# A change to a kernel

A Trainium2 kernel in Tile. Each change is traced through the code before it is run; then its result is given, and at the end why.

## The inputs

From the reference program:

~~~python
D_MODEL = 1024
BATCH = 1
SEQ = 512
DEPTH = 1
N_META = 16
D_FF = 2816
EPS = 1e-6
FOURIER_GROUPS = 8
FOURIER_GROUP_DIM = 64
D_FOURIER = FOURIER_GROUPS * FOURIER_GROUP_DIM
D_SCONV = 512
SCONV_WIDTH = 3
DN_HEADS = 4
DN_HEAD_DIM = 128
D_DN = DN_HEADS * DN_HEAD_DIM
DN_CONV_WIDTH = 3
CHUNK = 64
N_BRANCH = 3
PROJ_SIZES = (D_FOURIER, 3 * D_SCONV, 3 * D_DN, D_DN, 2 * DN_HEADS, 2 * DN_HEADS, N_BRANCH * D_MODEL)
D_IN_PROJ = D_FOURIER + 3 * D_SCONV + 3 * D_DN + D_DN + 4 * DN_HEADS + N_BRANCH * D_MODEL
kernel_name = "hybrid_fourier_shortconv_gdn_encoder"
_drawn_inputs = setup_inputs
def setup_inputs(seed: int = 0) -> dict:
    key = jax.random.key(seed)
    ks = jax.random.split(key, 20)
    f32 = jnp.float32
    def dense(k, shape, fan_in):
        return jax.random.normal(k, shape, f32) * fan_in ** -0.5
    x = jax.random.normal(ks[0], (BATCH, SEQ, D_MODEL), f32)
    meta_tokens = jax.random.normal(ks[1], (N_META, D_MODEL), f32)
    norm_gains = 1.0 + 0.05 * jax.random.normal(ks[2], (DEPTH, 6, D_MODEL), f32)
    ffn1_wi = dense(ks[3], (DEPTH, D_MODEL, 2 * D_FF), D_MODEL)
    ffn1_wo = dense(ks[4], (DEPTH, D_FF, D_MODEL), D_FF)
    ffn2_wi = dense(ks[5], (DEPTH, D_MODEL, 2 * D_FF), D_MODEL)
    ffn2_wo = dense(ks[6], (DEPTH, D_FF, D_MODEL), D_FF)
    w_in = dense(ks[7], (DEPTH, D_MODEL, D_IN_PROJ), D_MODEL)
    sconv_w = dense(ks[8], (DEPTH, SCONV_WIDTH, D_SCONV), SCONV_WIDTH)
    dn_conv_w = dense(ks[9], (DEPTH, DN_CONV_WIDTH, 3 * D_DN), DN_CONV_WIDTH)
    dn_A_log = jnp.log(jax.random.uniform(ks[10], (DEPTH, 2, DN_HEADS), f32, 1.0, 16.0))
    dt = jnp.exp(jax.random.uniform(ks[11], (DEPTH, 2, DN_HEADS), f32,
                                    math.log(1e-3), math.log(1e-1)))
    dn_dt_bias = dt + jnp.log(-jnp.expm1(-dt))
    dn_norm = 1.0 + 0.05 * jax.random.normal(ks[12], (DEPTH, DN_HEAD_DIM), f32)
    w_fourier = dense(ks[13], (DEPTH, D_FOURIER, D_MODEL), D_FOURIER)
    w_sconv_out = dense(ks[14], (DEPTH, D_SCONV, D_MODEL), D_SCONV)
    w_dn_out = dense(ks[15], (DEPTH, D_DN, D_MODEL), D_DN)
    w_out = dense(ks[16], (DEPTH, D_MODEL, D_MODEL), D_MODEL)
    return {"x": x, "meta_tokens": meta_tokens, "norm_gains": norm_gains,
            "ffn1_wi": ffn1_wi, "ffn1_wo": ffn1_wo, "ffn2_wi": ffn2_wi, "ffn2_wo": ffn2_wo,
            "w_in": w_in, "sconv_w": sconv_w, "dn_conv_w": dn_conv_w, "dn_A_log": dn_A_log,
            "dn_dt_bias": dn_dt_bias, "dn_norm": dn_norm, "w_fourier": w_fourier,
            "w_sconv_out": w_sconv_out, "w_dn_out": w_dn_out, "w_out": w_out}
def setup_inputs(seed=0):
    import zlib
    import numpy as np
    out = dict(_drawn_inputs(seed))
    spreads = {}
    factors = {'dn_norm': 3.975}
    for name, (base, spread) in spreads.items():
        noise = np.random.default_rng([zlib.crc32(name.encode()), seed]).standard_normal(out[name].shape)
        drawn = base * np.exp(spread * noise) if base else spread * noise
        out[name] = __import__('jax').numpy.asarray(drawn.astype(out[name].dtype))
    for name, factor in factors.items():
        out[name] = (out[name] * factor).astype(out[name].dtype)
    return out
~~~

## The kernel

This version passes the check below. Parts that the changes do not touch are left out, as marked.

~~~python
import math
from contextlib import ExitStack
import numpy as np
import concourse.bass as bass
import concourse.tile as tile
from concourse import bass_utils, mybir
F32 = mybir.dt.float32
F32R = mybir.dt.float32r
I32 = mybir.dt.int32
AF = mybir.ActivationFunctionType
ALU = mybir.AluOpType
PSUM = bass.MemoryType.PSUM
DRAM = bass.MemoryType.DRAM
P = 128
NM = 16
S = 512
L = S + NM
D = 1024
FF = 2816
KD = D // P
KF = FF // P
HN = L // 2
NH = 4
EPS = 1e-6
OUT = (P, KD * S)
WARM = 9
AHEAD = 150
XW = 5.0
KW = 9.0
QW = 12.0
AB = 3.0
KB = 5
SB0 = 4
SB1 = 5
FIN = 10.0
FV = 4.0
KN = 13.0
SC = 1.8
ZW = 14.0
# ... lines 40 to 45 left out
FW = 8.0
NFOLD = L // 2 + 1
NTAB = 266
_C = {}
# ... lines 50 to 55 left out
NCONST = _o
def constants():
    c = np.zeros((P, NCONST), np.float32)
    def put(n, a):
        o, w = _C[n]
        c[:, o:o + w] = a
    i = np.arange(P)
    same = (i[:, None] // 64) == (i[None, :] // 64)
# ... lines 64 to 84 left out
    live = (n < NFOLD)[:, None]
# ... lines 86 to 88 left out
    def __init__(self, a, m, b, joined):
        self.u = slice(a, b)
        self.halves = (slice(a, m), slice(m, b))
        self.joined = joined
ALLC = Cols(0, HN, L, False)
NEAR = Cols(NM - 4, HN + 6, L, False)
REAL = Cols(NM, NM + S // 2, L, True)
class Out:
    def __init__(self, full, half):
        self.full, self.half = full, half
class Tensor:
    def __init__(self, nc):
        self.e, self.at = nc.tensor, 0.0
    def matmul(self, out, lhsT, rhs, **kw):
        n = 1
        for d in rhs.shape[1:]:
            n *= d
        m = 1
        for d in lhsT.shape[1:]:
            m *= d
        if rhs.dtype == F32R:
            self.at += max(0.107, n / 2400 + 0.0025)
        else:
            self.at += 4 * max(0.0535 * m / P, n / 2400)
        return self.e.matmul(out, lhsT, rhs, **kw)
    def transpose(self, *a):
        self.at += 0.109
        return self.e.transpose(*a)
class K:
    def __init__(self, tc, A, ctx):
        self.tc, self.nc, self.A = tc, tc.nc, A
        self.n = 0
        self.sides = []
        self.T = Tensor(tc.nc)
        e = ctx.enter_context
        self.cp = e(tc.tile_pool(name="cp", bufs=1))
        self.xp = e(tc.tile_pool(name="xp", bufs=1))
        self.wp = e(tc.tile_pool(name="wp", bufs=3))
        self.tp = e(tc.tile_pool(name="tp", bufs=1))
        self.pb = e(tc.tile_pool(name="pb", bufs=4, space=PSUM))
        self.pd = e(tc.tile_pool(name="pd", bufs=4, space=PSUM))
    def uid(self, s):
        self.n += 1
        return f"{s}_{self.n}"
    def t(self, pool, tag, shape, dt=F32, bufs=None):
        kw = {} if bufs is None else {"bufs": bufs}
        return pool.tile(shape, dt, tag=tag, name=self.uid(tag), **kw)
    def big(self):
        return self.t(self.pb, "pb", [P, 512])
    def dnp(self):
        return self.t(self.pd, "pd", [P, 512])
    def c(self, n):
        o, w = _C[n]
        return self.const[:, o:o + w]
    def xtile(self, dt=F32R):
        return self.t(self.xp, "x", [P, KD, L], dt, 2)
    def htile(self):
        return self.t(self.xp, "h", [P, KD, L])
    def ytile(self, shape=None, dt=F32):
        return self.t(self.xp, "y", shape or [P, KD, HN], dt, 2)
    def small(self):
        return self.t(self.tp, "s", [P, HN], F32, 2)
    def side(self, gen, wait):
        self.sides.append([self.T.at + wait, gen])
    def tick(self):
        for s in list(self.sides):
            if s[0] <= self.T.at:
                w = next(s[1], None)
                if w is None:
                    self.sides.remove(s)
                else:
                    s[0] = self.T.at + w
    def drain_to(self, name):
        while any(g.__name__ == name for _, g in self.sides):
            self.T.at = max(self.T.at, min(s[0] for s in self.sides))
            self.tick()
    def drain(self):
        while self.sides:
            self.T.at = max(self.T.at, min(s[0] for s in self.sides))
            self.tick()
    def load(self, src, nk=KD):
        nc = self.nc
        with self.tc.high_priority(AHEAD):
            st = self.t(self.wp, "ws", [P, KD, P], F32, 2)
            h = self.t(self.wp, "wh", [P, KD, P], F32R)
            l = self.t(self.wp, "wl", [P, KD, P], F32R)
            nc.sync.dma_start(st[:, :nk], src)
            nc.scalar.copy(h[:, :nk], st[:, :nk])
            nc.vector.tensor_tensor(l[:, :nk], st[:, :nk], h[:, :nk].bitcast(F32), op=ALU.subtract)
        return h, l
    def split(self, h, l, src):
        self.nc.scalar.copy(h, src)
        self.nc.vector.tensor_tensor(l, src, h.bitcast(F32), op=ALU.subtract)
    def mm(self, views, w, x, wk, xk, start, stop):
        (h, l), (xh, xl) = w, x
        for i, (a, b) in enumerate(((h, xh), (h, xl), (l, xh))):
            for p, c in views:
                self.T.matmul(p, a[:, wk], b[:, xk, c], start=start and i == 0, stop=stop and i == 2)
    def outs(self, C, new=None):
        new = new or self.big
        if C.joined:
            b = new()
            w = S // 2
            return Out([(b, C.u)], [(b[:, i * w:(i + 1) * w], C.halves[i]) for i in range(2)])
        v = [(new()[:, :c.stop - c.start], c) for c in C.halves]
        return Out(v, v)
    def unit(self, src, x, C, nk=KD, new=None):
        w, o = self.load(src, nk), self.outs(C, new)
        for k in range(nk):
            if k:
                self.tick()
            self.mm(o.full, w, x, k, k, k == 0, k == nk - 1)
        return o
    def stat(self, parts):
        nc, T = self.nc, self.T
        w = parts[0][0].shape[1]
        n = -(-w // P)
        q = w // n
        m = n * len(parts)
        b = self.dnp()
        for i, (acc, _) in enumerate(parts):
            for j in range(n):
                T.matmul(b[:q, i * n + j:i * n + j + 1], acc[:, j * q:(j + 1) * q], self.ones[:, :1], start=True, stop=True)
        rt = self.t(self.tp, "rt", [P, 8])
        self.root(b[:q, :m], rt[:q, :m])
        yield 1.5
        for i, (_, dst) in enumerate(parts):
            b = self.dnp()
            for j in range(n):
                T.matmul(b[:, j * q:(j + 1) * q], rt[:q, i * n + j:i * n + j + 1].to_broadcast([q, P]), self.ident[:q, :q],
                         start=True, stop=True)
            nc.scalar.copy(dst, b[:, :w])
    def root(self, ps, dst):
        self.nc.scalar.activation(dst, ps, AF.Sqrt, bias=self.eps[:ps.shape[0]])
        self.nc.vector.reciprocal(dst, dst)
    def xstat(self, C, hT, rx):
        V, ACT = self.nc.vector, self.nc.scalar
        W = C.halves[0].stop - C.halves[0].start
# ... lines 227 to 235 left out
        def gen():
            for acc, dst in parts:
                ps = self.dnp()[:, :W]
                self.T.matmul(ps, self.ones, acc, start=True, stop=True)
                self.root(ps, dst)
            yield 0.0
        self.side(gen(), XW)
    def start_y(self, C):
        W = C.halves[0].stop - C.halves[0].start
        y = [self.ytile() for _ in range(2)]
        acc = [self.t(self.tp, "acc", [P, HN], F32, 2)[:, :W] for _ in range(2)]
        return y, acc
    def evict_y(self, ya, m, ps, gain=None, table=KD - 2):
        y, acc = ya
        ACT, V = self.nc.scalar, self.nc.vector
        for i, p in ps:
            w = acc[i].shape[1]
            if gain is None:
                ACT.copy(y[i][:, m, :w], p)
            else:
                ACT.activation(y[i][:, m, :w], p, AF.Copy, scale=self.gains[:, gain, m:m + 1])
            if m == 0:
                ACT.activation(acc[i], p, AF.Square)
            else:
                sq = self.t(self.tp, "sy", [P, HN], F32, 1)[:, :w]
                ACT.activation(sq, p, AF.Square)
                V.tensor_tensor(acc[i], acc[i], sq, op=ALU.add)
        if m == table:
            ACT.activation(self.junk, acc[0][:, :1], AF.Sqrt)
    def part(self, tile, x, c, w, ahead=None):
        m, flat = tile
        p = self.big()[:, :w]
        for i, (wt, a, b) in enumerate(flat):
            if ahead:
                ahead()
            self.mm([(p, c)], wt, x, a, b, i == 0, i == len(flat) - 1)
        return p
    def start(self, xT, gpre, srcs):
        nc, T, C = self.nc, self.T, ALLC
        V, ACT = nc.vector, nc.scalar
        hT = self.htile()
        x = (self.xtile(), self.xtile())
        self.rx = rx = self.t(self.tp, "rx", [P, L])
        ys = [self.ytile() for _ in range(2)]
        ws = [(ys[i // 2][:, :, (i % 2) * P:(i % 2 + 1) * P], self.t(self.wp, "wh", [P, KD, P], F32R),
               self.t(self.wp, "wl", [P, KD, P], F32R)) for i in range(len(srcs))]
        pieces = [slice(0, 1), slice(1, 2), slice(2, 4), slice(4, 6), slice(6, 8)]
        with self.tc.high_priority():
            for n, q in enumerate(pieces):
                nc.sync.dma_start(hT[:, q], xT[:, q])
                nc.sync.dma_start(ws[0][0][:, q], srcs[0][:, q])
                if n == 0:
                    nc.sync.dma_start(self.gains, self.A["gains"])
                for src, (st, _, _) in zip(srcs[1:], ws[1:]):
                    nc.sync.dma_start(st[:, q], src[:, q])
            for q in pieces:
                for i, (st, h, l) in enumerate(ws):
                    ACT.copy(h[:, q], st[:, q])
                    V.tensor_tensor(l[:, q], st[:, q], h[:, q].bitcast(F32), op=ALU.subtract)
                    if i == 0:
                        for k in range(q.start, q.stop):
                            g = self.gains[:, gpre, k:k + 1]
                            ACT.activation(x[0][:, k], hT[:, k], AF.Copy, scale=g)
                            V.scalar_tensor_tensor(x[1][:, k], hT[:, k], g, x[0][:, k].bitcast(F32),
                                                   op0=ALU.mult, op1=ALU.subtract)
        nc.sync.dma_start(self.ident, self.A["ident"])
        warm = self.dnp()
        for _ in range(WARM):
            T.matmul(warm[:, :P], self.ones, self.ones, start=True, stop=True)
        os = [self.outs(C), self.outs(C), self.outs(C, self.dnp)]
        order = [(j, k) for k in range(KB) for j in range(3)] + [(j, k) for j in range(3) for k in range(KB, KD)]
        for j, k in order:
            self.mm(os[j].full, ws[j][1:], x, k, k, k == 0, k == KD - 1)
        self.xstat(C, hT, rx)
        return hT, (x, os)
    def edge(self, C, hT, ya, gpost, gpre, tail, switch, nxt):
        nc = self.nc
        V, ACT = nc.vector, nc.scalar
        W = C.halves[0].stop - C.halves[0].start
        r = self.t(self.tp, "r", [P, L])
        x = (self.xtile(), self.xtile())
        self.rx = rx = self.t(self.tp, "rx", [P, L])
        def step(i, k):
            c = C.halves[i]
            t = self.small()[:, :W]
            V.scalar_tensor_tensor(t, ya[0][i][:, k, :W], self.gains[:, gpost, k:k + 1], r[:, c],
                                   op0=ALU.mult, op1=ALU.mult)
            V.tensor_tensor(hT[:, k, c], hT[:, k, c], t, op=ALU.add)
            g = self.gains[:, gpre, k:k + 1]
            ACT.activation(x[0][:, k, c], hT[:, k, c], AF.Copy, scale=g)
            V.scalar_tensor_tensor(x[1][:, k, c], hT[:, k, c], g, x[0][:, k, c].bitcast(F32),
                                   op0=ALU.mult, op1=ALU.subtract)
        tiles, tx, tc = tail()
        for t in tiles:
            self.evict_y(ya, t[0], [(0, self.part(t, tx, tc[0], W))], table=tiles[0][0] - 1)
        post = [self.stat([(ya[1][i], r[:, C.halves[i]])]) for i in range(2)]
        def early():
            for _ in range(5):
                yield
            next(post[0])
            for _ in range(4):
                yield
            next(post[0], None)
            for k in range(3):
                step(0, k)
        e = early()
        for t in tiles:
            self.evict_y(ya, t[0], [(1, self.part(t, tx, tc[1], W, lambda: next(e, None)))], table=-1)
        for k in range(3, KD):
            step(0, k)
        switch()
        ws = [self.load(a) for a in nxt]
        os = [self.outs(C), self.outs(C), self.outs(C, self.dnp)]
        LAG = 2
        for i in range(KD + LAG):
            if i in (SB0, SB1):
                next(post[1], None)
            for j in range(3):
                k = i - (LAG if j == 2 else 0)
                if 0 <= k < KD:
                    self.mm(os[j].half[:1], ws[j], x, k, k, k == 0, k == KD - 1)
        for k in range(KD):
            step(1, k)
            for j in range(3):
                self.mm(os[j].half[1:], ws[j], x, k, k, k == 0, k == KD - 1)
        self.xstat(C, hT, rx)
        return x, os
    def finish(self, hT, ya, tail, out):
        nc, T = self.nc, self.T
        V, ACT = nc.vector, nc.scalar
        W = S // 2
        cA, cB = REAL.halves
        y, acc = ya
        (tile,), tx, tc = tail()
        last = tile[0]
        outA = out[:, :KD * W].rearrange("p (k c) -> p k c", k=KD)
        outB = out[:, KD * W:].rearrange("p (t f) -> p t f", t=2)
        r = self.t(self.tp, "r", [P, L])
        rt = self.t(self.tp, "rt", [P, 8])
        two = lambda a: a.rearrange("p k l -> p (k l)")[:, :2 * D].rearrange("p (t f) -> p t f", t=2)
        hB, oB = two(self.xtile(F32)), two(self.xtile(F32))
        ident = self.ident
        yT = []
        self.evict_y(ya, last, [(0, self.part(tile, tx, tc[0], W))], 5, -1)
        bs = []
        def early():
            for _ in range(5):
                yield
            st = self.stat([(acc[0], r[:, cA])])
            next(st)
            for _ in range(4):
                yield
            next(st, None)
            for k in range(KD):
                t = self.small()
                V.tensor_tensor(t[:, :W], y[0][:, k, :W], r[:, cA], op=ALU.mult)
                V.tensor_tensor(hT[:, k, cA], hT[:, k, cA], t[:, :W], op=ALU.add)
                (nc.sync if k % 2 else nc.scalar).dma_start(outA[:, k], hT[:, k, cA])
            for _ in range(2):
                yield
            for t in range(2):
                for f in range(2):
                    b = self.big()
                    for i in range(4):
                        T.transpose(b[:, i * P:(i + 1) * P],
                                    hT[:, 4 * f + i, cB.start + t * P:cB.start + (t + 1) * P], ident)
                        if i % 2:
                            yield
                    ACT.copy(hB[:, t, f * 512:(f + 1) * 512], b)
            bs.extend(self.big() for _ in range(2))
            yT.extend([self.dnp() for _ in range(2)] for _ in range(2))
            for m in range(last):
                for t in range(2):
                    T.transpose(yT[t][m // 4][:, (m % 4) * P:(m % 4 + 1) * P], y[1][:, m, t * P:(t + 1) * P], ident)
                if m % 2:
                    yield
            for t in range(2):
                T.matmul(bs[t][:, :1], acc[1][:, t * P:(t + 1) * P], self.ones[:, :1], start=True, stop=False)
        e = early()
        p = self.part(tile, tx, tc[1], W, lambda: next(e, None))
        for _ in e:
            pass
        sq = self.t(self.tp, "sy", [P, HN], F32, 1)
        ACT.activation(sq[:, :W], p, AF.Square)
        ACT.activation(y[1][:, last, :W], p, AF.Copy, scale=self.gains[:, 5, last:last + 1])
        for t in range(2):
            T.matmul(bs[t][:, :1], sq[:, t * P:(t + 1) * P], self.ones[:, :1], start=False, stop=True)
            self.root(bs[t][:, :1], rt[:, t:t + 1])
        for t in range(2):
            T.transpose(yT[t][last // 4][:, (last % 4) * P:(last % 4 + 1) * P], y[1][:, last, t * P:(t + 1) * P], ident)
        for t in range(2):
            for f in range(2):
                c = slice(f * 512, (f + 1) * 512)
                V.scalar_tensor_tensor(oB[:, t, c], yT[t][f], rt[:, t:t + 1], hB[:, t, c], op0=ALU.mult, op1=ALU.add)
                (nc.sync if f else nc.scalar).dma_start(outB[:, t, c], oB[:, t, c])
    def scaled(self, dst, o, off=0):
        for p, c in o.full:
            self.nc.vector.tensor_tensor(dst[:, c.start + off:c.stop + off], p, self.rx[:, c], op=ALU.mult)
    def raw(self, dst, o, off=0):
        for p, c in o.full:
            self.nc.scalar.copy(dst[:, c.start + off:c.stop + off], p)
    def open_ffn(self):
        ctx = ExitStack()
        gp = ctx.enter_context(self.tc.tile_pool(name=self.uid("gp"), bufs=1))
        self.gp = gp
        self.t3 = lambda: self.t(gp, "t3", [P, 530], F32, 3)
        return ctx
    def ffn(self, pre, wi, wo, C, gain=None):
        nc = self.nc
        x, os = pre
        gh = self.t(self.gp, "gh", [P, KF, L], F32R)
        gl = self.t(self.gp, "gl", [P, KF, L], F32R)
        u = C.u
        def pair(m, a, b):
            nc.vector.tensor_tensor(a[:, u], a[:, u], b[:, u], op=ALU.mult)
            self.split(gh[:, m, u], gl[:, m, u], a[:, u])
        def silu(a):
            nc.scalar.activation(a[:, u], a[:, u], AF.Silu)
        y = self.ytile().rearrange("p k c -> p (k c)")
        a, b, a1 = (y[:, i * L:(i + 1) * L] for i in range(3))
        for t, o in zip((a, b, a1), os):
            self.raw(t, o)
        o, o2, o3 = (self.unit(wi[i], x, C, new=n) for i, n in ((KF + 1, None), (2, None), (KF + 2, self.dnp)))
        self.drain()
        for t in (a, b):
            nc.vector.tensor_tensor(t[:, u], t[:, u], self.rx[:, u], op=ALU.mult)
        silu(a)
        pair(0, a, b)
        nc.vector.tensor_tensor(a1[:, u], a1[:, u], self.rx[:, u], op=ALU.mult)
        silu(a1)
        b = self.t3()
        self.scaled(b, o)
        pair(1, a1, b)
        for m in range(2, KF):
            a = self.t3()
            self.scaled(a, o2 if m == 2 else self.unit(wi[m], x, C))
            silu(a)
            b = self.t3()
            self.scaled(b, o3 if m == 2 else self.unit(wi[KF + m], x, C))
            pair(m, a, b)
        ya = self.start_y(C)
        chunks = [(k0, min(8, KF - k0)) for k0 in range(0, KF, 8)]
        g = (gh, gl)
        for m in range(KD - 1):
            o = self.outs(C)
            for k0, n in chunks:
                w = self.load(wo[m][:, k0:k0 + n], n)
                for k in range(n):
                    self.mm(o.full, w, g, k, k0 + k, k0 + k == 0, k0 + k == KF - 1)
            self.evict_y(ya, m, [(i, p) for i, (p, _) in enumerate(o.half)], gain)
        def tail():
            ws = [(self.load(wo[KD - 1][:, k0:k0 + n], n), n, k0) for k0, n in chunks]
            return [(KD - 1, [(w, k, k0 + k) for w, n, k0 in ws for k in range(n)])], g, C.halves
        return ya, tail
    def open_mixer(self):
        ctx = ExitStack()
        tc, nc, A = self.tc, self.nc, self.A
        mp = self.mp = ctx.enter_context(tc.tile_pool(name="mp", bufs=1))
        self.dr = ctx.enter_context(tc.tile_pool(name="dr", bufs=1, space=DRAM))
        self.dctx = ctx.enter_context(ExitStack())
        self.dp = self.dctx.enter_context(tc.tile_pool(name="dp", bufs=1))
        self.t3 = lambda: self.t(mp, "t3", [P, 530], F32, 6)
        self.t2 = lambda: self.t(mp, "t2", [P, 512], F32, 4)
        self.const = self.t(mp, "const", [P, NCONST])
        nc.sync.dma_start(self.const, A["const"])
        self.convw = self.t(mp, "convw", [P, 16, 3])
        nc.sync.dma_start(self.convw, A["convw"])
        self.dnpar = self.t(mp, "dnpar", [P, 17])
        nc.sync.dma_start(self.dnpar, A["dnpar"])
        return ctx
    def mixer(self, pre, hT):
# ... lines 507 to 516 left out
        st = self.dn_new(0)
# ... lines 518 to 521 left out
        o2 = self.unit(A["win"][17], x, NEAR)
        o3 = self.unit(A["win"][24], x, ALLC, new=self.dnp)
# ... lines 524 to 530 left out
        ks = [self.qkv(st, 1, j, self.act(0, 1, j, raws[j])) for j in range(2)]
# ... lines 532 to 534 left out
        nc.vector.tensor_tensor(self.rx2, self.rx, self.rx, op=ALU.mult)
        def front():
            kn = self.knorm(st, ks)
            yield next(kn)
            next(kn, None)
            self.qkv(st, 0, 0, self.act(0, 0, 0, raws[2]))
            yield F1
            self.qkv(st, 0, 1, self.act(0, 0, 1, q1))
            yield F1
            self.qkv(st, 2, 0, self.act(0, 2, 0, v0))
# ... lines 545 to 555 left out
        st = self.dn_new(1)
        self.side(self.knorm(st, [self.qkv(st, 1, j, kk[j]) for j in range(2)]), 0.0)
# ... lines 558 to 576 left out
        dh, dl = self.ytile([P, 4, S], F32R), self.ytile([P, 4, S], F32R)
        def last():
            for h in (0, 1):
                self.split(dh[:, h], dl[:, h], self.dn_out[0][:, h].rearrange("p t c -> p (t c)"))
            self.drain()
            self.side(self.dn_finish(1, sz), 0.0)
            self.tick()
        def ready():
            self.drain()
            for h in (0, 1):
                self.split(dh[:, 2 + h], dl[:, 2 + h], self.dn_out[1][:, h].rearrange("p t c -> p (t c)"))
            self.dctx.close()
            mm = self.dctx.enter_context(self.tc.tile_pool(name="mm", bufs=1))
            return self.t(mm, "mh", [P, KD, S], F32R), self.t(mm, "ml", [P, KD, S], F32R)
        mh, ml = self.branch(2, A["wdn"], (dh, dl), partial, last=last, ready=ready)
        hT = self.htile()
        nc.sync.dma_start(hT[:, :, NM:], self.keep)
        ya = self.start_y(REAL)
        CS = Cols(0, S // 2, S, True)
        NT = 3
        for m in range(KD - NT):
            o = self.outs(CS)
            w = self.load(A["wout"][m])
            for k in range(KD):
                self.mm(o.full, w, (mh, ml), k, k, k == 0, k == KD - 1)
            self.evict_y(ya, m, [(i, p) for i, (p, _) in enumerate(o.half)], table=KD - NT - 1)
        def tail():
            ws = [(m, self.load(A["wout"][m])) for m in range(KD - NT, KD)]
            return [(m, [(w, k, k) for k in range(KD)]) for m, w in ws], (mh, ml), CS.halves
        return hT, ya, tail
    def branch(self, n, w, v, partial, first=False, last=None, ready=None):
        nc = self.nc
        def gate(m):
            o = self.unit(self.A["wg"][n * KD + m], self.x, REAL)
            g = self.t2()
            nc.vector.tensor_tensor(g, o.full[0][0], self.rx[:, NM:], op=ALU.mult)
            nc.scalar.activation(g, g, AF.Sigmoid)
            self.tick()
            return g
        def value(m, g, out):
            wt, ps = self.load(w[m], 4), self.big()
            for k in range(4):
                if k:
                    self.tick()
                self.mm([(ps, slice(0, S))], wt, v, k, k, k == 0, k == 3)
            if first:
                nc.vector.tensor_tensor(partial[:, m], g, ps, op=ALU.mult)
            else:
                nc.vector.tensor_tensor(g, g, ps, op=ALU.mult)
                nc.vector.tensor_tensor(partial[:, m], partial[:, m], g, op=ALU.add)
            if out is not None:
                self.split(out[0][:, m], out[1][:, m], partial[:, m])
            self.tick()
        if last:
            last()
        N = 4 if ready else 2
        gs = [gate(m) for m in range(N)]
        out = ready() if ready else None
        for m in range(KD):
            if m and m + N - 1 < KD:
                gs.append(gate(m + N - 1))
            value(m, gs[m], out)
        return out
    def fold(self, q, o, fh, fl):
        nc = self.nc
        H = L // 2
# ... lines 643 to 673 left out
        self.side(fold(), FW)
    def conv(self, dst, src, wi, n):
        nc = self.nc
        w = self.convw[:, wi]
        nc.scalar.activation(dst, src[:, 1:1 + n], AF.Copy, scale=w[:, 1:2])
        nc.vector.scalar_tensor_tensor(dst, src[:, 0:n], w[:, 0:1], dst, op0=ALU.mult, op1=ALU.add)
        nc.vector.scalar_tensor_tensor(dst, src[:, 2:2 + n], w[:, 2:3], dst, op0=ALU.mult, op1=ALU.add)
# ... lines 681 to 695 left out
        nc.vector.tensor_tensor(t, t, o.full[0][0], op=ALU.mult)
        self.split(sh[:, q], sl[:, q], t)
        self.tick()
    def ab_in(self, o):
        ab = self.t3()
        for p, c in o.full:
            self.nc.vector.tensor_tensor(ab[:16, c], p[:16], self.rx[:16, c], op=ALU.mult)
        self.side(self.ab(ab), AB)
    def ab(self, ab):
# ... lines 705 to 711 left out
        W = [P, 4, 2, 5]
        be = self.t(mp, "be", [P, 88])
# ... lines 714 to 726 left out
        V, ACT = nc.vector, nc.scalar
        V.tensor_tensor(la, la, b8(8), op=ALU.add)
# ... lines 729 to 731 left out
        ACT.activation(be, be, AF.Exp, scale=-1.0)
        V.tensor_scalar(f(beta), f(beta), 1.0, None, op0=ALU.add)
        V.reciprocal(f(beta), f(beta))
        V.tensor_scalar(f(s), f(e), 2.0, None, op0=ALU.add)
        V.reciprocal(f(s), f(s))
        V.tensor_tensor(f(s), f(s), f(e), op=ALU.mult)
        V.tensor_tensor(f(s2), f(s), f(s), op=ALU.mult)
        NT = 8
# ... lines 740 to 742 left out
        V.scalar_tensor_tensor(f(pl), f(pl), 1.0, f(s), op0=ALU.add, op1=ALU.mult)
        V.tensor_scalar(f(la), f(la), 0.0, None, op0=ALU.max)
        g = new("g")
        V.scalar_tensor_tensor(f(g), f(pl), 2.0, f(la), op0=ALU.mult, op1=ALU.add)
# ... lines 747 to 754 left out
        gc = new("gc")
# ... lines 756 to 759 left out
        gl = self.t(mp, "gl", [P, 2, 4, 2, 5])
# ... lines 761 to 764 left out
        self.beta, self.gc, self.eg, self.neg_eg, self.ekl, self.gl = beta, gc, eg, neg_eg, ekl, gl
    def dn_new(self, r):
        dp = self.dp
        return (r, self.t(dp, "kq", [P, 2, 8, P]), self.t(dp, "kn", [P, 2, 4, P]), self.t(dp, "vn", [P, 2, 4, P]),
                self.t(dp, "km", [32, 2, P]), self.t(dp, "vm", [32, 2, P]), self.t(dp, "kmT", [P, 2, 32]))
    def qkv_unit(self, st, kind, j):
        u = self.qkv(st, kind, j, self.pre(st[0], kind, j))
        self.tick()
        return u
    def pre(self, r, kind, j):
        o = self.unit(self.A["win"][16 + 4 * kind + 2 * r + j], self.x, NEAR if kind == 0 else ALLC)
        b = self.t3()
        self.scaled(b, o, 1)
        return self.act(r, kind, j, b)
    def act(self, r, kind, j, b):
        self.nc.vector.memset(b[:, 0:L + 2:L + 1], 0.0)
        u = self.t3()
        a = NM if kind == 0 else 0
        self.conv(u[:, a:L], b[:, a:], 4 + 4 * kind + 2 * r + j, L - a)
        self.nc.scalar.activation(u[:, a:L], u[:, a:L], AF.Silu)
        return u
    def qkv(self, st, kind, j, u):
        nc = self.nc
        V, ACT, T = nc.vector, nc.scalar, self.T
# ... lines 789 to 800 left out
            def gen():
                b = self.dnp()
                for t in range(4):
                    T.transpose(b[:, t * P:(t + 1) * P], u[:, NM + t * P:NM + (t + 1) * P], ident)
                self.sumsq(b, self.ssq[:, h])
                yield 0.0
# ... lines 807 to 811 left out
        def gen():
            bank, bm = self.dnp(), self.dnp()
            for i in range(4):
                T.transpose(bank[:, i * P:(i + 1) * P], u[:, NM + i * P:NM + (i + 1) * P], ident)
            T.transpose(bm[:32, :P], um, ident)
            ACT.copy(vn[:, j], bank.rearrange("p (t c) -> p t c", t=4))
            ACT.copy(vm[:, j], bm[:32, :P])
            yield 0.0
        self.side(gen(), QW)
    def knorm(self, st, ks):
        nc = self.nc
        V, ACT, T = nc.vector, nc.scalar, self.T
# ... lines 824 to 853 left out
        ACT.copy(kmT, bm[:, :64].rearrange("p (j c) -> p j c", j=2))
    def sumsq(self, bank, ss):
        rows = ss.shape[0]
        for t in range(ss.shape[1]):
            sq = self.t(self.mp, "sq", [P, P], F32, 2)
            self.nc.scalar.activation(sq[:rows], bank[:, t * P:(t + 1) * P], AF.Square, accum_out=ss[:, t:t + 1])
    def rsqrt(self, dst, src, scale=1.0):
        V = self.nc.vector
        x, t = (self.t(self.mp, "rs", [P, 10], F32, 4)[:, :src.shape[1]] for _ in range(2))
        V.tensor_scalar(x, src, scale, EPS, op0=ALU.mult, op1=ALU.add)
        i = dst.bitcast(I32)
        V.tensor_scalar(i, x.bitcast(I32), 1, None, op0=ALU.logical_shift_right)
        V.tensor_scalar(i, i, -1.0, float(0x5f3759df), op0=ALU.mult, op1=ALU.add)
        for _ in range(3):
            V.tensor_tensor(t, dst, dst, op=ALU.mult)
            V.scalar_tensor_tensor(t, t, -0.5, x, op0=ALU.mult, op1=ALU.mult)
            V.scalar_tensor_tensor(dst, t, 1.5, dst, op0=ALU.add, op1=ALU.mult)
    def dn_core(self, st, slack):
# ... lines 872 to 874 left out
        V, ACT, T = nc.vector, nc.scalar, self.T
# ... lines 876 to 878 left out
        beta, gc, eg, neg_eg, ekl = (m4(a) for a in (self.beta, self.gc, self.eg, self.neg_eg, self.ekl))
        gl = self.gl[:, :, hs].rearrange("p a h d t -> p a (h d) t")
        B4 = [P, 4, 4, 64]
        b4 = lambda a: a[:, :, 0:4, None].to_broadcast(B4)
        A_ = self.t(dp, "A", B4)
        E = self.t(dp, "EZ", B4)
        at = self.t(dp, "at", B4)
# ... lines 886 to 905 left out
        V.tensor_tensor(A_, E, b4(beta), op=ALU.mult)
# ... lines 907 to 924 left out
        G = [P, 16, 32]
# ... lines 926 to 965 left out
        Z = self.t(dp, "EZ", B4)
# ... lines 967 to 1005 left out
        O = self.t(dp, "O", [P, 2, 4, P], F32, 2)
        b, b2 = self.dnp(), self.dnp()
# ... lines 1008 to 1020 left out
        def decayed(s):
            for j, d in chains:
                hd, t = 2 * j + d, (s if d == 0 else 7 - s) // 2
                V.tensor_scalar(kd[:, (s // 2) % 2, hd], kn[:, j, t], ekl[:, hd, t:t + 1], None, op0=ALU.mult)
# ... lines 1025 to 1082 left out
    def dn_finish(self, r, sz):
        nc = self.nc
        V, ACT, T = nc.vector, nc.scalar, self.T
        O = self.dn_out[r]
# ... lines 1087 to 1095 left out
        V.tensor_tensor(ss, ss, rq, op=ALU.mult)
        V.tensor_tensor(ss, ss, rq, op=ALU.mult)
        ro = self.t(self.mp, "rq", [P, 2, 4], F32, 2)
        self.rsqrt(f(ro), f(ss), 1.0 / P)
        V.tensor_tensor(ro, ro, rq, op=ALU.mult)
# ... lines 1101 to 1110 left out
def body(tc, A):
    nc = tc.nc
    with ExitStack() as ctx:
        k = K(tc, A, ctx)
        ctx.enter_context(tc.manual_schedule(engines={mybir.EngineType.PE}))
        k.dn_out = {}
        k.gains = k.t(k.cp, "gains", [P, 6, KD])
# ... lines 1118 to 1122 left out
        nc.vector.memset(k.eps, EPS)
        pools = k.open_ffn()
        wi, wo = A["wi1"], A["wo1"]
        hT, pre = k.start(A["xT"], 0, [wi[0], wi[KF], wi[1]])
        for g in (1, 5):
            nc.vector.tensor_scalar(k.gains[:, g], k.gains[:, g], 0.5, None, op0=ALU.mult)
        ya, tail = k.ffn(pre, wi, wo, ALLC)
        def to_mixer():
            nonlocal pools
            pools.close()
            pools = k.open_mixer()
        pre = k.edge(ALLC, hT, ya, 1, 2, tail, to_mixer, [A["win"][20], A["win"][21], A["win"][16]])
        hT, ya, tail = k.mixer(pre, hT)
        def to_ffn():
            nonlocal pools
            pools.close()
            pools = k.open_ffn()
        wi, wo = A["wi2"], A["wo2"]
        pre = k.edge(REAL, hT, ya, 3, 4, tail, to_ffn, [wi[0], wi[KF], wi[1]])
        ya, tail = k.ffn(pre, wi, wo, REAL, 5)
        k.finish(hT, ya, tail, A["out"])
        pools.close()
def lay(w):
    k, m = w.shape
    return np.ascontiguousarray(w.reshape(k // P, P, m // P, P).transpose(2, 1, 0, 3))
def prep(i):
# ... lines 1149 to 1169 left out
def unlay(o):
    n = KD * S // 2
    a = o[:, :n].reshape(P, KD, S // 2).transpose(2, 1, 0).reshape(S // 2, D)
    b = o[:, n:].reshape(P, 2, D).transpose(1, 0, 2).reshape(S // 2, D)
    return np.ascontiguousarray(np.concatenate([a, b], 0)[None])
def kernel(**inputs):
# ... lines 1176 to 1178 left out
    for name, a in prep(inputs).items():
        arrays[f"in_{name}"] = a
        args[name] = nc.dram_tensor(f"in_{name}", a.shape, mybir.dt.from_np(a.dtype), kind="ExternalInput").ap()
    args["out"] = nc.dram_tensor("out_0", OUT, F32, kind="ExternalOutput").ap()
# ... lines 1183 to 1188 left out
~~~

## The check

Each version is built for the chip and then run in the instruction-level simulator with its race detector on. The run must end, and the outputs must be finite and agree with the reference within bounds. A version can fail by a data race, a semaphore race, a deadlock, NaN or inf, wrong values, a read of memory that it has not written, or a refusal by the build. The simulator fills memory that was never written with NaN and refuses most reads of bytes that still belong to an earlier tile. Tile gives a tile its slot at its first write; tiles of one tag take their slots in the order in which the code first writes them, while other ready work may be reordered; a deadlock over slots is found when the kernel is built. The race detector takes semaphore waits and drains, with what follows from them, as order. Queue order serves between TensorE's matmuls and transposes, except in the row-tile case below; on another engine it does not order a compute instruction's write after an earlier compute instruction's read, whatever the distance. It also counts as data races, when nothing orders them, two engines on one PSUM bank and 32-partition quadrant, reads included; two matmuls from different row tiles of one tiling mode into one bank and quadrant; and two Pool instructions in which different Q7 cores both read or both write the same 16 partitions, the cores being counted from each operand's start partition. A wait on an engine's compute instruction covers its earlier compute instructions. Most reads of SBUF or PSUM bytes last written under another tensor's name are refused, padding included.

## Change 1, to the kernel above

~~~diff
--- before.py
+++ after.py
@@ -25,6 +25,7 @@
 OUT = (P, KD * S)
 WARM = 9
 AHEAD = 150
+AHEAD2 = 150
 XW = 5.0
 KW = 9.0
 QW = 12.0
@@ -245,12 +246,15 @@
         y = [self.ytile() for _ in range(2)]
         acc = [self.t(self.tp, "acc", [P, HN], F32, 2)[:, :W] for _ in range(2)]
         return y, acc
-    def evict_y(self, ya, m, ps, gain=None, table=KD - 2):
+    def evict_y(self, ya, m, ps, gain=None, table=KD - 2, more=False):
         y, acc = ya
         ACT, V = self.nc.scalar, self.nc.vector
         for i, p in ps:
             w = acc[i].shape[1]
-            if gain is None:
+            if more:
+                V.tensor_tensor(y[i][:, m, :w], y[i][:, m, :w], p, op=ALU.add)
+                p = y[i][:, m, :w]
+            elif gain is None:
                 ACT.copy(y[i][:, m, :w], p)
             else:
                 ACT.activation(y[i][:, m, :w], p, AF.Copy, scale=self.gains[:, gain, m:m + 1])
@@ -260,6 +264,8 @@
                 sq = self.t(self.tp, "sy", [P, HN], F32, 1)[:, :w]
                 ACT.activation(sq, p, AF.Square)
                 V.tensor_tensor(acc[i], acc[i], sq, op=ALU.add)
+            if more and gain is not None:
+                ACT.activation(p, p, AF.Copy, scale=self.gains[:, gain, m:m + 1])
         if m == table:
             ACT.activation(self.junk, acc[0][:, :1], AF.Sqrt)
     def part(self, tile, x, c, w, ahead=None):
@@ -325,9 +331,9 @@
             ACT.activation(x[0][:, k, c], hT[:, k, c], AF.Copy, scale=g)
             V.scalar_tensor_tensor(x[1][:, k, c], hT[:, k, c], g, x[0][:, k, c].bitcast(F32),
                                    op0=ALU.mult, op1=ALU.subtract)
-        tiles, tx, tc = tail()
+        tiles, tx, tc, more = tail()
         for t in tiles:
-            self.evict_y(ya, t[0], [(0, self.part(t, tx, tc[0], W))], table=tiles[0][0] - 1)
+            self.evict_y(ya, t[0], [(0, self.part(t, tx, tc[0], W))], table=tiles[0][0] - 1, more=more)
         post = [self.stat([(ya[1][i], r[:, C.halves[i]])]) for i in range(2)]
         def early():
             for _ in range(5):
@@ -340,7 +346,7 @@
                 step(0, k)
         e = early()
         for t in tiles:
-            self.evict_y(ya, t[0], [(1, self.part(t, tx, tc[1], W, lambda: next(e, None)))], table=-1)
+            self.evict_y(ya, t[0], [(1, self.part(t, tx, tc[1], W, lambda: next(e, None)))], table=-1, more=more)
         for k in range(3, KD):
             step(0, k)
         switch()
@@ -366,8 +372,8 @@
         W = S // 2
         cA, cB = REAL.halves
         y, acc = ya
-        (tile,), tx, tc = tail()
-        last = tile[0]
+        tiles, tx, tc, more = tail()
+        last = tiles[-1][0]
         outA = out[:, :KD * W].rearrange("p (k c) -> p k c", k=KD)
         outB = out[:, KD * W:].rearrange("p (t f) -> p t f", t=2)
         r = self.t(self.tp, "r", [P, L])
@@ -376,7 +382,8 @@
         hB, oB = two(self.xtile(F32)), two(self.xtile(F32))
         ident = self.ident
         yT = []
-        self.evict_y(ya, last, [(0, self.part(tile, tx, tc[0], W))], 5, -1)
+        for t in tiles:
+            self.evict_y(ya, t[0], [(0, self.part(t, tx, tc[0], W))], 5, -1, more)
         bs = []
         def early():
             for _ in range(5):
@@ -412,12 +419,16 @@
             for t in range(2):
                 T.matmul(bs[t][:, :1], acc[1][:, t * P:(t + 1) * P], self.ones[:, :1], start=True, stop=False)
         e = early()
-        p = self.part(tile, tx, tc[1], W, lambda: next(e, None))
+        for t in tiles[:-1]:
+            self.evict_y(ya, t[0], [(1, self.part(t, tx, tc[1], W, lambda: next(e, None)))], 5, -1, more)
+        p = self.part(tiles[-1], tx, tc[1], W, lambda: next(e, None))
         for _ in e:
             pass
         sq = self.t(self.tp, "sy", [P, HN], F32, 1)
-        ACT.activation(sq[:, :W], p, AF.Square)
-        ACT.activation(y[1][:, last, :W], p, AF.Copy, scale=self.gains[:, 5, last:last + 1])
+        z = y[1][:, last, :W]
+        V.tensor_tensor(z, z, p, op=ALU.add)
+        ACT.activation(sq[:, :W], z, AF.Square)
+        ACT.activation(z, z, AF.Copy, scale=self.gains[:, 5, last:last + 1])
         for t in range(2):
             T.matmul(bs[t][:, :1], sq[:, t * P:(t + 1) * P], self.ones[:, :1], start=False, stop=True)
             self.root(bs[t][:, :1], rt[:, t:t + 1])
@@ -436,56 +447,206 @@
             self.nc.scalar.copy(dst[:, c.start + off:c.stop + off], p)
     def open_ffn(self):
         ctx = ExitStack()
-        gp = ctx.enter_context(self.tc.tile_pool(name=self.uid("gp"), bufs=1))
-        self.gp = gp
-        self.t3 = lambda: self.t(gp, "t3", [P, 530], F32, 3)
+        self.gp = ctx.enter_context(self.tc.tile_pool(name=self.uid("gp"), bufs=1))
         return ctx
-    def ffn(self, pre, wi, wo, C, gain=None):
+    def ev(self):
+        return self.t(self.gp, "ev", [P, 2, L], F32, 2)
+    def seven(self, hT, C, gpre):
         nc = self.nc
+        V, ACT = nc.vector, nc.scalar
+        W = C.halves[0].stop - C.halves[0].start
+        xn = [self.ytile() for _ in range(2)]
+        for k in range(KD):
+            for i, c in enumerate(C.halves):
+                V.scalar_tensor_tensor(xn[i][:, k, :W], hT[:, k, c], self.gains[:, gpre, k:k + 1], self.rx[:, c],
+                                       op0=ALU.mult, op1=ALU.mult)
+        A11, A12 = xn[0][:, 0:4, :W], xn[0][:, 4:8, :W]
+        A21, A22 = xn[1][:, 0:4, :W], xn[1][:, 4:8, :W]
+        h3, l3 = (self.t(self.gp, n, [P, 3, 4, HN], F32R) for n in ("h3", "l3"))
+        stage = lambda: self.ev().rearrange("p a c -> p (a c)").rearrange("p (k c) -> p k c", k=4)[:, :, :W]
+        X = {}
+        def put(n, h, l, src):
+            self.split(h, l, src)
+            X[n] = (h, l)
+        put(1, h3[:, 0, :, :W], l3[:, 0, :, :W], A11)
+        s5 = stage()
+        V.tensor_tensor(s5, A21, A22, op=ALU.subtract)
+        put(5, h3[:, 1, :, :W], l3[:, 1, :, :W], s5)
+        put(2, h3[:, 2, :, :W], l3[:, 2, :, :W], A12)
+        def rest():
+            h4, l4 = (self.xtile().rearrange("p a c -> p (a c)").rearrange("p (b k c) -> p b k c", b=4, k=4)[..., :W]
+                      for _ in range(2))
+            s6 = stage()
+            V.scalar_tensor_tensor(s6, s5, -1.0, A11, op0=ALU.mult, op1=ALU.subtract)
+            put(6, h4[:, 0], l4[:, 0], s6)
+            s7 = stage()
+            V.tensor_tensor(s7, A11, A21, op=ALU.add)
+            put(7, h4[:, 1], l4[:, 1], s7)
+            s3 = stage()
+            V.scalar_tensor_tensor(s3, A12, -1.0, s6, op0=ALU.mult, op1=ALU.subtract)
+            put(3, h4[:, 2], l4[:, 2], s3)
+            ACT.mul(h4[:, 3], A22, -1.0)
+            V.scalar_tensor_tensor(l4[:, 3], A22, -1.0, h4[:, 3].bitcast(F32), op0=ALU.mult, op1=ALU.subtract)
+            X[4] = (h4[:, 3], l4[:, 3])
+        return X, rest
+    def pair_load(self, w1, w2):
+        nc = self.nc
+        V = nc.vector
+        out = {}
+        with self.tc.high_priority(AHEAD2):
+            fa, fb, fc = (self.t(self.gp, "wf", [P, KD, P], F32, 4) for _ in range(3))
+            fd = self.t(self.wp, "ws", [P, KD, P], F32, 2)
+            lo, hi = slice(0, 4), slice(4, 8)
+            nc.sync.dma_start(fa[:, lo], w1[:, lo])
+            nc.sync.dma_start(fd[:, hi], w2[:, lo])
+            nc.sync.dma_start(fb[:, lo], w1[:, hi])
+            nc.sync.dma_start(fc[:, hi], w2[:, hi])
+            def put(f, a, b, w=KD, tag="w", pool=self.wp, bufs=None):
+                h = self.t(pool, tag + "h", [P, w, P], F32R, bufs)
+                l = self.t(pool, tag + "l", [P, w, P], F32R, bufs)
+                self.split(h, l, f[:, :w])
+                for n, q in ((a, lo), (b, hi)):
+                    if n:
+                        out[n] = (h[:, q], l[:, q])
+            V.tensor_tensor(fa[:, hi], fa[:, lo], fd[:, hi], op=ALU.add)
+            put(fa, 1, 5)
+            V.tensor_tensor(fb[:, hi], fa[:, hi], fc[:, hi], op=ALU.add)
+            put(fb, 2, 6)
+            V.tensor_tensor(fc[:, lo], fd[:, hi], fc[:, hi], op=ALU.add)
+            put(fc, 7, 3)
+            V.tensor_tensor(fd[:, lo], fb[:, hi], fb[:, lo], op=ALU.add)
+            put(fd, 4, None, 4, "w4", self.gp, 1)
+        return out
+    def ffn(self, pre, wi, wo, C, hT, gpre, gain=None):
+        nc = self.nc
+        V, ACT, T = nc.vector, nc.scalar, self.T
         x, os = pre
-        gh = self.t(self.gp, "gh", [P, KF, L], F32R)
-        gl = self.t(self.gp, "gl", [P, KF, L], F32R)
         u = C.u
-        def pair(m, a, b):
-            nc.vector.tensor_tensor(a[:, u], a[:, u], b[:, u], op=ALU.mult)
-            self.split(gh[:, m, u], gl[:, m, u], a[:, u])
+        W = C.halves[0].stop - C.halves[0].start
+        chunks = [range(0, 6), range(6, 14), range(14, KF)]
+        def gtiles():
+            return tuple(self.t(self.gp, n, [P, KD, L], F32R) for n in ("gh", "gl"))
+        def pair(g, m, a, b):
+            V.tensor_tensor(a, a, b, op=ALU.mult)
+            self.split(g[0][:, m, u], g[1][:, m, u], a)
         def silu(a):
-            nc.scalar.activation(a[:, u], a[:, u], AF.Silu)
-        y = self.ytile().rearrange("p k c -> p (k c)")
-        a, b, a1 = (y[:, i * L:(i + 1) * L] for i in range(3))
+            ACT.activation(a[:, u], a[:, u], AF.Silu)
+        g = gtiles()
+        e0, e1 = self.ev(), self.ev()
+        a, b, a1, b1 = e0[:, 0], e0[:, 1], e1[:, 0], e1[:, 1]
         for t, o in zip((a, b, a1), os):
             self.raw(t, o)
         o, o2, o3 = (self.unit(wi[i], x, C, new=n) for i, n in ((KF + 1, None), (2, None), (KF + 2, self.dnp)))
         self.drain()
         for t in (a, b):
-            nc.vector.tensor_tensor(t[:, u], t[:, u], self.rx[:, u], op=ALU.mult)
+            V.tensor_tensor(t[:, u], t[:, u], self.rx[:, u], op=ALU.mult)
         silu(a)
-        pair(0, a, b)
-        nc.vector.tensor_tensor(a1[:, u], a1[:, u], self.rx[:, u], op=ALU.mult)
+        pair(g, 0, a[:, u], b[:, u])
+        V.tensor_tensor(a1[:, u], a1[:, u], self.rx[:, u], op=ALU.mult)
         silu(a1)
-        b = self.t3()
-        self.scaled(b, o)
-        pair(1, a1, b)
-        for m in range(2, KF):
-            a = self.t3()
-            self.scaled(a, o2 if m == 2 else self.unit(wi[m], x, C))
-            silu(a)
-            b = self.t3()
-            self.scaled(b, o3 if m == 2 else self.unit(wi[KF + m], x, C))
-            pair(m, a, b)
-        ya = self.start_y(C)
-        chunks = [(k0, min(8, KF - k0)) for k0 in range(0, KF, 8)]
-        g = (gh, gl)
-        for m in range(KD - 1):
-            o = self.outs(C)
-            for k0, n in chunks:
-                w = self.load(wo[m][:, k0:k0 + n], n)
+        self.scaled(b1, o)
+        pair(g, 1, a1[:, u], b1[:, u])
+        e = self.ev()
+        self.scaled(e[:, 0], o2)
+        silu(e[:, 0])
+        self.scaled(e[:, 1], o3)
+        pair(g, 2, e[:, 0, u], e[:, 1, u])
+        X, rest = self.seven(hT, C, gpre)
+        e = self.ev()
+        self.scaled(e[:, 0], self.unit(wi[3], x, C))
+        silu(e[:, 0])
+        self.scaled(e[:, 1], self.unit(wi[KF + 3], x, C))
+        pair(g, 3, e[:, 0, u], e[:, 1, u])
+        seeded = [self.dnp()[:, :W] for _ in range(3)]
+        seeds = [seeded[:2], seeded[2:]]
+        def product(n, st, bank, start):
+            (wh, wl), (xh, xl) = st.w[n], X[n]
+            for k in range(4):
+                for i, (p, q) in enumerate(((wh, xh), (wh, xl), (wl, xh))):
+                    T.matmul(bank, p[:, k], q[:, k], start=start and k == 0 and i == 0, stop=k == 3 and i == 2,
+                             skip_group_check=True)
+        class Pair:
+            pass
+        count = 0
+        def begin(m):
+            nonlocal count
+            st = Pair()
+            st.m, st.w = m, self.pair_load(wi[m], wi[KF + m])
+            if not count:
+                for s in seeded:
+                    T.matmul(s, st.w[1][0][:, 0], X[1][0][:, 0], start=True, stop=True)
+            st.b0, st.b1, st.b2 = self.big()[:, :W], seeds[0][count % 2], seeds[1][0]
+            count += 1
+            st.ev = self.ev()
+            product(1, st, st.b0, True)
+            ACT.copy(st.b1, st.b0)
+            return st
+        def five(st):
+            b4 = self.big()[:, :W]
+            product(5, st, b4, True)
+            st.p5 = self.t(self.gp, "p5", [P, HN], F32, 2)[:, :W]
+            ACT.copy(st.p5, b4)
+        def two(st):
+            product(2, st, st.b0, False)
+            ACT.activation(st.ev[:, 0, :W], st.b0, AF.Silu)
+        def six(st):
+            product(6, st, st.b1, False)
+            ACT.copy(st.b2, st.b1)
+        def seven(st):
+            product(7, st, st.b2, False)
+            V.tensor_tensor(st.ev[:, 1, W:2 * W], st.b2, st.p5, op=ALU.add)
+            product(3, st, st.b1, False)
+            V.scalar_tensor_tensor(st.ev[:, 1, :W], st.b1, -1.0, st.p5, op0=ALU.mult, op1=ALU.subtract)
+        def four(st, g, m):
+            product(4, st, st.b2, False)
+            ACT.activation(st.ev[:, 0, W:2 * W], st.b2, AF.Silu, scale=-1.0)
+            pair(g, m, st.ev[:, 0, :2 * W], st.ev[:, 1, :2 * W])
+        rest_done = False
+        ya = None
+        st = begin(4)
+        five(st)
+        two(st)
+        rest()
+        six(st)
+        for ci, ms in enumerate(chunks):
+            final = ci == len(chunks) - 1
+            for m in ms:
+                if m < 4:
+                    continue
+                nxt = begin(m + 1) if m + 1 < KF else None
+                seven(st)
+                if nxt:
+                    five(nxt)
+                four(st, g, m - ms.start)
+                if nxt:
+                    two(nxt)
+                    if m + 1 < ms.stop:
+                        six(nxt)
+                st = nxt
+            if ya is None:
+                ya = self.start_y(C)
+            n, gc = len(ms), g
+            k0 = ms.start
+            for m in range(KD - 3 if final else KD):
+                o, w = self.outs(C), self.load(wo[m][:, k0:k0 + n], n)
                 for k in range(n):
-                    self.mm(o.full, w, g, k, k0 + k, k0 + k == 0, k0 + k == KF - 1)
-            self.evict_y(ya, m, [(i, p) for i, (p, _) in enumerate(o.half)], gain)
+                    self.mm(o.full, w, gc, k, k, k == 0, k == n - 1)
+                ps = [(i, p) for i, (p, _) in enumerate(o.half)]
+                if final:
+                    self.evict_y(ya, m, ps, gain, more=True)
+                else:
+                    for i, p in ps:
+                        y = ya[0][i][:, m, :W]
+                        if ci:
+                            V.tensor_tensor(y, y, p, op=ALU.add)
+                        else:
+                            ACT.copy(y, p)
+            if not final:
+                six(st)
+                g = gtiles()
         def tail():
-            ws = [(self.load(wo[KD - 1][:, k0:k0 + n], n), n, k0) for k0, n in chunks]
-            return [(KD - 1, [(w, k, k0 + k) for w, n, k0 in ws for k in range(n)])], g, C.halves
+            ws = [(m, self.load(wo[m][:, k0:k0 + n], n)) for m in range(KD - 3, KD)]
+            return [(m, [(w, k, k) for k in range(n)]) for m, w in ws], gc, C.halves, True
         return ya, tail
     def open_mixer(self):
         ctx = ExitStack()
@@ -602,7 +763,7 @@
             self.evict_y(ya, m, [(i, p) for i, (p, _) in enumerate(o.half)], table=KD - NT - 1)
         def tail():
             ws = [(m, self.load(A["wout"][m])) for m in range(KD - NT, KD)]
-            return [(m, [(w, k, k) for k in range(KD)]) for m, w in ws], (mh, ml), CS.halves
+            return [(m, [(w, k, k) for k in range(KD)]) for m, w in ws], (mh, ml), CS.halves, False
         return hT, ya, tail
     def branch(self, n, w, v, partial, first=False, last=None, ready=None):
         nc = self.nc
@@ -1126,7 +1287,7 @@
         hT, pre = k.start(A["xT"], 0, [wi[0], wi[KF], wi[1]])
         for g in (1, 5):
             nc.vector.tensor_scalar(k.gains[:, g], k.gains[:, g], 0.5, None, op0=ALU.mult)
-        ya, tail = k.ffn(pre, wi, wo, ALLC)
+        ya, tail = k.ffn(pre, wi, wo, ALLC, hT, 0)
         def to_mixer():
             nonlocal pools
             pools.close()
@@ -1139,7 +1300,7 @@
             pools = k.open_ffn()
         wi, wo = A["wi2"], A["wo2"]
         pre = k.edge(REAL, hT, ya, 3, 4, tail, to_ffn, [wi[0], wi[KF], wi[1]])
-        ya, tail = k.ffn(pre, wi, wo, REAL, 5)
+        ya, tail = k.ffn(pre, wi, wo, REAL, hT, 4, 5)
         k.finish(hT, ya, tail, A["out"])
         pools.close()
 def lay(w):
~~~

### Trace

1. The diff, hunk by hunk.
- `AHEAD2 = 150`: a priority constant.
- `evict_y`: with `more=True` it adds `p` into `y`, squares from `y`, and applies the gain afterwards.
- `edge`, `finish`: `tail()` now gives four values; `finish` takes three tiles and adds the last one into `y[1]`.
- `open_ffn`, `ev`: pool `gp` loses `t3` and gains tag `ev`, `[P, 2, L]`, 2 slots.
- `seven`: two `y` tiles `xn`, `h3`/`l3`, a stage tile `s5` of tag `ev`; `rest` adds two `x` tiles and stages `s6`, `s7`, `s3`.
- `pair_load`: `wf` (4 slots), `ws`, three pairs of `wh`/`wl`, `w4h`/`w4l`.
- `ffn`: `gh`/`gl` shrink to `[P, KD, L]`; three seeded `pd` banks; seven products per pair; three chunks of `wo`.
- Mixer's `tail` gains `False`; `body` passes `hT` and the gain row.

2. Is the seven-product algebra right? A is normalised x (row = token half, column = D half). B11, B21 are w1 lo, hi; B12, B22 are w2 lo, hi. `fa` hi is B11+B12, `fb` hi is B11+B12+B22, `fc` lo is B12+B22, `fd` lo is the sum of all four.
- `b0` = A11·B11 + A12·B21, which is C11.
- `b1` after 6 is P1+P6, and `b2` after 7 is A22(B11+B12+B22) − A21·B11. Adding `p5` = (A21−A22)(B11+B12) leaves A21·B12 + A22·B22, which is C22.
- `b1` after 3, negated, less `p5`, is A11·B12 + A12·B22, which is C12.
- `b2` after 4, with X4 = −A22, is −(A21·B11 + A22·B21); `Silu, scale=-1.0` turns the sign.
All four quadrants come out exact, and `ev[:, 0]` and `ev[:, 1]` hold them in token order, so the arithmetic is sound.

3. Do the seeded accumulations add? `T.matmul(s, ..., start=True, stop=True)` sets the written bits on W columns and 128 partitions of each seeded bank. After that only `ACT.copy` and `start=False` products write those banks. The Trainium skill's PSUM page says that ScalarE writes leave the bits alone and that a matmul without `first_mm` adds where they are set. The three tiles stay live, so no other tile's `first_mm` can enter their banks. `b0` gets its bits from `product(1, st, st.b0, True)`. The seeds hold.

4. Who writes `rx` and `hT` before `seven` reads them? By the end of `self.drain()` the `xstat` side has run, before `seven`, and `scaled` already needs `rx`. `hT` comes from the loads in `start`, or from `edge`'s steps for REAL. Both are written under those names.

5. Do the `y` and `x` slots turn over? `xn` takes two `y` slots once the staged weights of `start` are done with them. `start_y` gives tiles that are first written after chunk 0, and `xn` is last read in `rest()`. `h4`/`l4` need both `x` slots; their last reader is `self.unit(wi[KF + 3], x, C)`, which comes before `begin(4)`. That order works.

6. The `ev` tag has two slots. In order of first write:
- `e0` and `e1` (m = 0, 1) take slots 0 and 1.
- `e` for m = 2 follows after `pair(g, 0, ...)` frees a slot.
- `s5` in `seven`: `V.tensor_tensor(s5, A21, A22, op=ALU.subtract)`.
- `e` for m = 3, released after `pair(g, 3, ...)`.
- `st.ev` of `begin(4)`, allocated there but first written in `two(st)`: `ACT.activation(st.ev[:, 0, :W], st.b0, AF.Silu)`.
- `s6`, `s7`, `s3` in `rest()`.
Is `s5` finished when `st.ev` gets its slot? Its split was in `seven`, but `rest` still reads it: `V.scalar_tensor_tensor(s6, s5, -1.0, A11, ...)`. So `s5` keeps one slot. `st.ev` takes the slot of m = 3's `e`.

7. What does `s6` then find? Its first write is the very instruction that last reads `s5`, so `s5` cannot release before `s6` has a slot. The other slot is `st.ev`'s, whose last access is `pair(g, m, st.ev[:, 0, :2 * W], ...)` in `four(st)`. That needs `product(7, ...)` and `product(3, ...)`, which read X[7] and X[3] from `s7` and `s3`; `six(st)` before them needs X[6] from `s6`. Three tiles are wanted in two slots: `s5`, `st.ev`, `s6`. Both possible releases come after the blocked write.

8. Can reordering rescue it? Swapping would need `s6` written before `st.ev`, but tiles of one tag are first written in code order, and `two(st)` stands before `rest()`. Nor would freeing `s5` be enough: `s6` lives until `V.scalar_tensor_tensor(s3, A12, -1.0, s6, ...)`, and `s7` has its first write in between while `st.ev` is still live, so a third tile is wanted again. `high_priority` covers no write of an `ev` tile. The same calls run in both FFNs, and the first already stops.

9. Could a space refusal come earlier? Per partition, `gp` holds gh/gl 33792, ev 8448, h3/l3 25344, wf 16384, w4 4096, p5 2112, in all 90176 bytes. The old pool held 92928 + 6432 = 99360. The FFN pool shrinks, so no refusal for space follows from it.

10. Weight slots: `wh` has 3, and a pair takes 3. At a chunk's end the next pair's 1/5 tile is spent and its 2/6 and 7/3 tiles are live, leaving one slot for each `wo` load in turn. `w4h` has one slot, freed by `four(st)` before the next pair's product 4. `p5` has two slots for two live pairs. Nothing blocks there.

11. Chunk indices: 0–5, 6–13 and 14–21 give at most 8 rows of `gh`, which is KD. The first trip of `ms` writes rows 4 and 5, the middle and last chunks rows 0–7. `final` evicts m = 0..4 and the tail m = 5..7; `table=-1` with `5` as gain matches `evict_y`'s order. In `finish`, `range(last)` transposes `y[1]` rows 0–6 inside `early`, while rows 5 and 6 are completed by evictions written before the last `part`. With 8 `ahead` calls per tile the first two tiles make 16 advances. `early` has by then used five waits, the first `next(st)`, four more, two more, and begun its 8 image transposes at two yields per group, so row transposes start during the last tile. The rows are complete by then.

12. Ranking: the slot cycle in `ev` holds on every schedule and is found while the kernel is being built, ahead of any value or race. The forecast is a deadlock over the two `ev` slots, at the first write of `s6`.

Verdict before the run: it deadlocks (chance of passing: 4 in 100).

### Result

The version deadlocked.

~~~text
DeadlockException: Deadlock detected!
Tile ws_142_1081 (needed by I-1084, InstDMACopy from kernel.py::176) is waiting for a slot of tag 'ws' of pool 'wp' (bufs=2); all of that tag's slots are held by ws_107_839, ws_123_965.
Tile w4h_114_860 (needed by I-862, InstTensorCopy from kernel.py::181) is waiting for a slot of tag 'w4h' of pool 'gp_6' (bufs=1); all of that tag's slots are held by w4h_93_757.
Tile wh_110_850 (needed by I-852, InstTensorCopy from kernel.py::181) is waiting for a slot of tag 'wh' of pool 'wp' (bufs=3); all of that tag's slots are held by wh_108_845, wh_89_747, wh_91_752.
Tile ev_101_809 (needed by I-810, InstTensorScalarPtr from kernel.py::480) is waiting for a slot of tag 'ev' of pool 'gp_6' (bufs=2); all of that tag's slots are held by ev_68_603, ev_96_765.
Tile wf_122_964 (needed by I-969, InstDMACopy from kernel.py::503) is waiting for a slot of tag 'wf' of pool 'gp_6' (bufs=4); all of that tag's slots are held by wf_105_837, wf_106_838, wf_120_962, wf_121_963.
If the tiles on a line above must be live at the same time, raise bufs= for their tag or give some of them another tag.
  line 1344, in kernel: with tile.TileContext(nc) as tc:
~~~

## Trying a fix

Steps 6 to 8 found this: `ev_101_809` is `s6`, held off by `ev_68_603`, `s5`, and `ev_96_765`, `st.ev`. The other lines queue behind it. A repair must write `s6`, `s7` and `s3` before `st.ev`; swapping two calls does so without more space.

~~~diff
--- before.py
+++ after.py
@@ -606,6 +606,6 @@
         st = begin(4)
         five(st)
+        rest()
         two(st)
-        rest()
         six(st)
         for ci, ms in enumerate(chunks):
~~~

After the swap `s6` takes the slot of m = 3's `e`, `s7` that of `s5`, and `s3` that of `s7` once its split is done. `st.ev` follows when a stage is released, and no stage waits for a product. Space and TensorE order are unchanged. The remaining risk is a fault hidden so far: a race, a later slot cycle, or rounding in the seven products. The recounted weight slots and algebra speak against it. Chance of passing: 80 in 100.

The patched version passed the check.

The run confirms that the slot cycle is gone and that no second fault showed; the patched version was not run on a chip. The patch cures the fault. It gives up only the freedom to write `st.ev` before the stages. "A repair must write" is too strong: a third slot in `ev`, or a tag of its own for `st.ev`, would also break the cycle by recount, at the cost of space.

## Why change 1 failed

The rule is the stated slot rule: a tile takes its slot at its first write, in code order within the tag. In the FFN before the change, `t3` had three slots and served only the `b` of pair 1 and the `a` and `b` of each later trip. No tile's first write was the last reader of another that held a slot while a third waited on its result.

On a chip. The build stops while the instructions are being ordered, so no program exists and nothing reaches a chip.

The trace in hindsight. The forecast was right, and by the true cause: steps 6 to 8 decided it. One detail of step 11 is false: `early` makes 16 image transposes, four in each of four groups, with 8 yields, not 8 transposes; its conclusion does not change. Recounted, step 9's 90176 and 99360 bytes hold, and so do step 11's 16 advances: the row transposes begin at advance 20, inside the last tile.

Step 4 rested partly on the left-out part of `xstat` for who writes `rx`. The deadlock alone settled only the `ev` cycle. The patched version then ran the algebra, the seeded banks, the weight slots and the `finish` order, none of which the patch touches, and passed, so the conclusions of steps 2 to 5, 10 and 11 are borne out. The trace named no second fault, and none showed.

To carry over. When scratch tiles are added under a tag that other code also uses, list the tag's first writes in code order with each tile's last use. For each write that needs a new slot while all of the tag's slots are held, check that at least one tile holding a slot can be released without that write and without anything that waits on it. Here neither could: the write was itself the last reader of one holder, and the other holder waited on its result.
